# FFN Strassen-Winograd operands: where the second-half sums S1 to S4 and A22 are stored, and the order in which they and the first gate products are formed

A Trainium2 kernel in Tile, reviewed for correctness before it was run.

## The reference

~~~python
import jax, jax.numpy as jnp
from jax import lax
import numpy as np
D_MODEL = 1024
BATCH = 1
SEQ = 1024
DEPTH = 1
CHUNK = 64
Q_BLOCK = 128
MIX_WIDTH = D_MODEL
RW_HEADS = 8
RW_HEAD_DIM = 64
RW_WIDTH = RW_HEADS * RW_HEAD_DIM
RW_DECAY_LORA = 64
RW_AAA_LORA = 64
RW_GATE_LORA = 128
RW_GN_EPS = 64e-5
MLA_HEADS = 4
MLA_NOPE_DIM = 64
MLA_ROPE_DIM = 32
MLA_V_DIM = 64
MLA_QK_DIM = MLA_NOPE_DIM + MLA_ROPE_DIM
MLA_Q_RANK = 256
MLA_KV_RANK = 128
MLA_WIDTH = MLA_HEADS * MLA_V_DIM
ROPE_THETA = 10000.0
SB_HEADS = 4
SB_HEAD_DIM = 64
SB_WIDTH = SB_HEADS * SB_HEAD_DIM
FFN_HIDDEN = -(-8 * D_MODEL // (3 * 256)) * 256
NORM_EPS = 1e-6
NEG_INF = -1e30
RW_SPLITS = (RW_WIDTH, RW_WIDTH, RW_WIDTH, RW_DECAY_LORA, RW_AAA_LORA, RW_GATE_LORA)
RW_COLS = sum(RW_SPLITS)
REST_SPLITS = (MLA_Q_RANK, MLA_KV_RANK, MLA_ROPE_DIM, SB_WIDTH, SB_WIDTH, SB_WIDTH)
IN_COLS = RW_COLS + sum(REST_SPLITS)
kernel_name = "hybrid_rwkv7_mla_stickbreak_trunk"
def _split_points(sizes):
    return [int(v) for v in np.cumsum(sizes)[:-1]]
def rms_norm(x, g):
    xf = x.astype(jnp.float32)
    y = xf * lax.rsqrt(jnp.mean(xf * xf, axis=-1, keepdims=True) + NORM_EPS)
    return (y * g.astype(jnp.float32)).astype(x.dtype)
def token_shift(p, mu):
    prev = jnp.pad(p, ((0, 0), (1, 0), (0, 0)))[:, :-1]
    return p + mu * (prev - p)
def to_heads(t, n_heads):
    B, T, C = t.shape
    return t.reshape(B, T, n_heads, C // n_heads).transpose(0, 2, 1, 3)
def from_heads(t):
    B, H, T, d = t.shape
    return t.transpose(0, 2, 1, 3).reshape(B, T, H * d)
def rotary_tables(positions):
    inv_freq = ROPE_THETA ** (-jnp.arange(0, MLA_ROPE_DIM, 2, dtype=jnp.float32) / MLA_ROPE_DIM)
    ang = positions.astype(jnp.float32)[..., None] * inv_freq
    return jnp.cos(ang)[:, :, None, :], jnp.sin(ang)[:, :, None, :]
def apply_rotary(x, cos, sin):
    xf = x.astype(jnp.float32)
    x1, x2 = jnp.split(xf, 2, axis=-1)
    return jnp.concatenate([x1 * cos - x2 * sin, x1 * sin + x2 * cos], axis=-1).astype(x.dtype)
def rwkv7_time_mix(r, k, v, wd, ad, gd, w_up, w0, a_up, a0, g_up, k_k, k_a, r_k, ln_g, ln_b):
    B, T, _ = r.shape
    f32 = jnp.float32
    w = -jax.nn.softplus(-(w0 + jnp.tanh(wd) @ w_up)) - 0.5
    decay = jnp.exp(-jnp.exp(w.astype(f32)))
    a = jax.nn.sigmoid(a0 + ad @ a_up)
    g = jax.nn.sigmoid(gd) @ g_up
    heads = lambda t: t.reshape(B, T, RW_HEADS, RW_HEAD_DIM).astype(f32)
    kk = heads(k * k_k)
    kk = kk * lax.rsqrt(jnp.sum(kk * kk, axis=-1, keepdims=True) + 1e-12)
    k = k * (1 + (a - 1) * k_a)
    rh, kh, vh, wh, ah = heads(r), heads(k), heads(v), heads(decay), heads(a)
    a_vec = -kk
    b_vec = kk * ah
    def step(S, inp):
        r_t, w_t, k_t, v_t, a_t, b_t = inp
        sa = jnp.einsum('bhij,bhj->bhi', S, a_t)
        S = S * w_t[:, :, None, :] + sa[..., None] * b_t[:, :, None, :] + v_t[..., None] * k_t[:, :, None, :]
        return S, jnp.einsum('bhij,bhj->bhi', S, r_t)
    seq = tuple(jnp.swapaxes(t, 0, 1) for t in (rh, wh, kh, vh, a_vec, b_vec))
    S0 = jnp.zeros((B, RW_HEADS, RW_HEAD_DIM, RW_HEAD_DIM), f32)
    _, y = lax.scan(step, S0, seq)
    y = jnp.swapaxes(y, 0, 1)
    mu = jnp.mean(y, axis=-1, keepdims=True)
    var = jnp.mean(jnp.square(y - mu), axis=-1, keepdims=True)
    y = ((y - mu) * lax.rsqrt(var + RW_GN_EPS)).reshape(B, T, RW_WIDTH) * ln_g.astype(f32) + ln_b.astype(f32)
    bonus = jnp.sum(rh * kh * r_k.astype(f32), axis=-1, keepdims=True) * vh
    y = y + bonus.reshape(B, T, RW_WIDTH)
    return (y * g.astype(f32)).astype(r.dtype)
def chunk_causal_softmax_attention(q, k, v, scale):
    B, H, T, dk = q.shape
    nb = T // Q_BLOCK
    qb = jnp.moveaxis(q.reshape(B, H, nb, Q_BLOCK, dk), 2, 0)
    k_chunk = jnp.arange(T) // CHUNK
    def one_block(args):
        q_blk, i = args
        q_chunk = (i * Q_BLOCK + jnp.arange(Q_BLOCK)) // CHUNK
        s = jnp.einsum('bhqd,bhkd->bhqk', q_blk, k).astype(jnp.float32) * scale
        s = jnp.where(k_chunk[None, :] <= q_chunk[:, None], s, NEG_INF)
        p = jax.nn.softmax(s, axis=-1).astype(v.dtype)
        return jnp.einsum('bhqk,bhkd->bhqd', p, v)
    out = lax.map(one_block, (qb, jnp.arange(nb)))
    return jnp.moveaxis(out, 0, 2).reshape(B, H, T, v.shape[-1])
def stick_breaking_attention(q, k, v):
    B, H, T, d = q.shape
    nb = T // Q_BLOCK
    qb = jnp.moveaxis(q.reshape(B, H, nb, Q_BLOCK, d), 2, 0)
    k_pos = jnp.arange(T)
    scale = d ** -0.5
    def one_block(args):
        q_blk, i = args
        q_pos = i * Q_BLOCK + jnp.arange(Q_BLOCK)
        strict = k_pos[None, :] < q_pos[:, None]
        z = jnp.einsum('bhqd,bhkd->bhqk', q_blk, k).astype(jnp.float32) * scale
        log_stay = jnp.where(strict, jax.nn.log_sigmoid(-z), 0.0)
        shifted = jnp.pad(log_stay[..., 1:], ((0, 0), (0, 0), (0, 0), (0, 1)))
        log_after = lax.cumsum(shifted, axis=3, reverse=True)
        w = jnp.where(strict, jnp.exp(jax.nn.log_sigmoid(z) + log_after), 0.0)
        return jnp.einsum('bhqk,bhkd->bhqd', w.astype(v.dtype), v)
    out = lax.map(one_block, (qb, jnp.arange(nb)))
    return jnp.moveaxis(out, 0, 2).reshape(B, H, T, d)
def setup_inputs(seed: int = 0) -> dict:
    key = jax.random.key(seed)
    ks = iter(jax.random.split(key, 32))
    f32 = jnp.float32
    L = DEPTH
    def nrm(shape, scale):
        return jax.random.normal(next(ks), shape, f32) * scale
    def gain(shape):
        return 1.0 + nrm(shape, 0.02)
    x = jax.random.normal(next(ks), (BATCH, SEQ, D_MODEL), f32)
    offsets = jax.random.randint(next(ks), (BATCH, 1), 0, 8192, dtype=jnp.int32)
    positions = offsets + jnp.arange(SEQ, dtype=jnp.int32)[None, :]
    return {
        "x": x,
        "positions": positions,
        "attn_norm_g": gain((L, D_MODEL)),
        "w_in": nrm((L, D_MODEL, IN_COLS), D_MODEL ** -0.5),
        "rw_shift_mu": jax.random.uniform(next(ks), (L, RW_COLS), f32),
        "rw_w_up": nrm((L, RW_DECAY_LORA, RW_WIDTH), 0.5 * RW_DECAY_LORA ** -0.5),
        "rw_w0": jax.random.uniform(next(ks), (L, RW_WIDTH), f32, -6.0, 0.0),
        "rw_a_up": nrm((L, RW_AAA_LORA, RW_WIDTH), RW_AAA_LORA ** -0.5),
        "rw_a0": nrm((L, RW_WIDTH), 0.1),
        "rw_g_up": nrm((L, RW_GATE_LORA, RW_WIDTH), RW_GATE_LORA ** -0.5),
        "rw_k_k": 0.85 + nrm((L, RW_WIDTH), 0.02),
        "rw_k_a": gain((L, RW_WIDTH)),
        "rw_r_k": nrm((L, RW_HEADS, RW_HEAD_DIM), 0.1),
        "rw_ln_g": gain((L, RW_WIDTH)),
        "rw_ln_b": nrm((L, RW_WIDTH), 0.02),
        "mla_cq_norm_g": gain((L, MLA_Q_RANK)),
        "mla_ckv_norm_g": gain((L, MLA_KV_RANK)),
        "mla_w_uq": nrm((L, MLA_Q_RANK, MLA_HEADS * MLA_QK_DIM), MLA_Q_RANK ** -0.5),
        "mla_w_ukv": nrm((L, MLA_KV_RANK, MLA_HEADS * (MLA_NOPE_DIM + MLA_V_DIM)), MLA_KV_RANK ** -0.5),
        "mla_q_norm_g": gain((L, MLA_QK_DIM)),
        "mla_k_norm_g": gain((L, MLA_QK_DIM)),
        "w_o": nrm((L, MIX_WIDTH, D_MODEL), MIX_WIDTH ** -0.5),
        "ffn_norm_g": gain((L, D_MODEL)),
        "ffn_w_gate": nrm((L, D_MODEL, FFN_HIDDEN), D_MODEL ** -0.5),
        "ffn_w_up": nrm((L, D_MODEL, FFN_HIDDEN), D_MODEL ** -0.5),
        "ffn_w_down": nrm((L, FFN_HIDDEN, D_MODEL), FFN_HIDDEN ** -0.5),
    }
def reference(x, positions, attn_norm_g, w_in, rw_shift_mu, rw_w_up, rw_w0, rw_a_up, rw_a0, rw_g_up,
              rw_k_k, rw_k_a, rw_r_k, rw_ln_g, rw_ln_b, mla_cq_norm_g, mla_ckv_norm_g, mla_w_uq, mla_w_ukv,
              mla_q_norm_g, mla_k_norm_g, w_o, ffn_norm_g, ffn_w_gate, ffn_w_up, ffn_w_down):
    B, T, _ = x.shape
    cos, sin = rotary_tables(positions)
    rw_pts = _split_points(RW_SPLITS)
    rest_pts = _split_points(REST_SPLITS)
    for l in range(DEPTH):
        h = rms_norm(x, attn_norm_g[l]) @ w_in[l]
        rw_cols = token_shift(h[..., :RW_COLS], rw_shift_mu[l])
        r, k, v, wd, ad, gd = jnp.split(rw_cols, rw_pts, axis=-1)
        c_q, c_kv, k_rope, sb_q, sb_k, sb_v = jnp.split(h[..., RW_COLS:], rest_pts, axis=-1)
        y_rw = rwkv7_time_mix(r, k, v, wd, ad, gd, rw_w_up[l], rw_w0[l], rw_a_up[l], rw_a0[l], rw_g_up[l],
                              rw_k_k[l], rw_k_a[l], rw_r_k[l], rw_ln_g[l], rw_ln_b[l])
        q = (rms_norm(c_q, mla_cq_norm_g[l]) @ mla_w_uq[l]).reshape(B, T, MLA_HEADS, MLA_QK_DIM)
        kv = (rms_norm(c_kv, mla_ckv_norm_g[l]) @ mla_w_ukv[l]).reshape(B, T, MLA_HEADS, MLA_NOPE_DIM + MLA_V_DIM)
        k_nope, v_mla = jnp.split(kv, [MLA_NOPE_DIM], axis=-1)
        k_full = jnp.concatenate(
            [k_nope, jnp.broadcast_to(k_rope[:, :, None, :], (B, T, MLA_HEADS, MLA_ROPE_DIM))], axis=-1)
        q = rms_norm(q, mla_q_norm_g[l])
        k_full = rms_norm(k_full, mla_k_norm_g[l])
        q = jnp.concatenate([q[..., :MLA_NOPE_DIM], apply_rotary(q[..., MLA_NOPE_DIM:], cos, sin)], axis=-1)
        k_full = jnp.concatenate(
            [k_full[..., :MLA_NOPE_DIM], apply_rotary(k_full[..., MLA_NOPE_DIM:], cos, sin)], axis=-1)
        o_mla = chunk_causal_softmax_attention(
            q.transpose(0, 2, 1, 3), k_full.transpose(0, 2, 1, 3), v_mla.transpose(0, 2, 1, 3),
            MLA_QK_DIM ** -0.5)
        y_mla = from_heads(o_mla)
        o_sb = stick_breaking_attention(to_heads(sb_q, SB_HEADS), to_heads(sb_k, SB_HEADS), to_heads(sb_v, SB_HEADS))
        y_sb = from_heads(o_sb)
        mixed = jnp.concatenate([y_rw, y_mla.astype(y_rw.dtype), y_sb.astype(y_rw.dtype)], axis=-1)
        x = x + (mixed @ w_o[l]).astype(x.dtype)
        hn = rms_norm(x, ffn_norm_g[l])
        x = x + ((jax.nn.silu(hn @ ffn_w_gate[l]) * (hn @ ffn_w_up[l])) @ ffn_w_down[l]).astype(x.dtype)
    return x
_drawn_inputs = setup_inputs
def setup_inputs(seed=0):
    import zlib
    import numpy as np
    out = dict(_drawn_inputs(seed))
    spreads = {}
    factors = {'attn_norm_g': 3.396,
     'rw_w_up': 6.223,
     'rw_a0': 4.268,
     'rw_k_k': 60.808,
     'rw_k_a': 6.794,
     'rw_ln_g': 60.16,
     'rw_ln_b': 62.704,
     'mla_cq_norm_g': 8.0,
     'mla_ckv_norm_g': 8.0,
     'mla_q_norm_g': 8.0,
     'mla_k_norm_g': 8.0,
     'ffn_norm_g': 18.755}
    for name, (base, spread) in spreads.items():
        noise = np.random.default_rng([zlib.crc32(name.encode()), seed]).standard_normal(out[name].shape)
        drawn = base * np.exp(spread * noise) if base else spread * noise
        out[name] = __import__('jax').numpy.asarray(drawn.astype(out[name].dtype))
    for name, factor in factors.items():
        out[name] = (out[name] * factor).astype(out[name].dtype)
    return out
~~~

## The kernel before

This version deadlocked:

~~~text
DeadlockException: Deadlock detected!
Tile rffn_w_up0_8349 (needed by I-8350, InstDMACopy from kernel.py::1063) is waiting for a slot of tag 'sf' of pool 'qg' (bufs=3); all of that tag's slots are held by A22f_7434, S1f_7432, S3f_7433.
Tile rffn_w_gate4_9391 (needed by I-9392, InstDMACopy from kernel.py::1063) is waiting for a slot of tag 'rw' of pool 'qg' (bufs=1); all of that tag's slots are held by rffn_w_gate2_8799.
If the tiles on a line above must be live at the same time, raise bufs= for their tag or give some of them another tag.
  line 1269, in kernel: with _tile.TileContext(nc, schedule_with_timeline_sim=True) as tc:
~~~

Parts that the change does not touch are left out, as marked.

~~~python
import math
from contextlib import ExitStack
import concourse.bass as bass
import concourse.tile as tile
from concourse import mybir
from concourse.masks import make_identity
from concourse._compat import with_exitstack
F32 = mybir.dt.float32
F32R = mybir.dt.float32r
BF16 = mybir.dt.bfloat16
I32 = mybir.dt.int32
AF = mybir.ActivationFunctionType
ALU = mybir.AluOpType
AX = mybir.AxisListType
PSUM = bass.MemoryType.PSUM
DRAM = bass.MemoryType.DRAM
P = 128
T = 1024
D = 1024
NT = T // P
ND = D // P
HALF = 512
L = 64
NCH = T // L
RWW = 512
RWH = 8
IN_COLS = 2976
FFN = 2816
NF = FFN // P
C_CQ, C_CKV, C_KR, C_SQ, C_SK, C_SV = 1792, 2048, 2176, 2208, 2464, 2720
KAPPA = math.exp(-0.5)
NEG = -(2.0 ** 100)
MLA_SCALE = 96 ** -0.5
SB_SCALE = 64 ** -0.5
INV_FREQ = [1.0, 0.5623413324356079, 0.3162277638912201, 0.17782793939113617, 0.10000000149011612,
# ... lines 36 to 48 left out
def trunk_kernel(ctx: ExitStack, tc: tile.TileContext, a: dict, out: bass.AP):
    nc = tc.nc
    cp = ctx.enter_context(tc.tile_pool(name="cp", bufs=1))
    xp = ctx.enter_context(tc.tile_pool(name="xp", bufs=8))
    wp_cm = tc.tile_pool(name="wp", bufs=2, reuse_waits="tile")
    wp = wp_cm.__enter__()
    dr = ctx.enter_context(tc.tile_pool(name="dr", bufs=1, space=DRAM))
    psum = {}
    def psum_pool(name, **tags):
        if "cm" in psum:
            psum["cm"].__exit__(None, None, None)
        psum["cm"] = tc.tile_pool(name=name, bufs=1, space=PSUM, reuse_waits="tile")
        psum["pool"] = psum["cm"].__enter__()
        psum["tags"] = tags
    def bank(name, tag="b"):
        return psum["pool"].tile([P, HALF], F32, tag=tag, bufs=psum["tags"][tag], name=name)
# ... lines 65 to 67 left out
    LNEXP = "natural_log_exp_and_others"
# ... lines 69 to 73 left out
    bias_n = cp.tile([P, 6], F32, name="bias_n")
    ident = cp.tile([P, P], F32, name="ident")
# ... lines 76 to 79 left out
    gB = cp.tile([P, D], F32, tag="gB", name="gB_attn")
    nc.gpsimd.dma_start(gB, a["attn_norm_g"][0].partition_broadcast(P))
    posi = cp.tile([P, NT], I32, name="posi")
    cosT = cp.tile([P, NT, 16], F32, name="cosT")
    sinT = cp.tile([P, NT, 16], F32, name="sinT")
    kr = cp.tile([P, NT, 32], F32, name="kr")
    vec = cp.tile([P, N_ROWS], F32, name="vec")
    omu = cp.tile([P, 14], F32, name="omu")
    oka = cp.tile([P, 4], F32, name="oka")
    nwa = cp.tile([P, 8], F32, name="nwa")
    def vcol(r):
        return vec[:, r : r + 1]
    d_a = dr.tile([RWH, NCH, L, L], F32, name="d_a")
    d_ch = dr.tile([NCH, P, 4 * RWW], F32, name="d_ch")
# ... lines 94 to 96 left out
    d_v = dr.tile([T, RWW], F32, name="d_v")
    d_pl = dr.tile([RWW, NCH], F32, name="d_pl")
    d_x1t = dr.tile([RWH * NCH, L // 2, L // 2], F32, name="d_x1t")
    d_bv = dr.tile([4, P, T], F32, name="d_bv")
    d_sg = dr.tile([2, P, T], F32, name="d_sg")
    d_sq = dr.tile([4, P, T], F32, name="d_sq")
    d_sk = dr.tile([4, P, T], F32, name="d_sk")
    d_sv = dr.tile([4, T, P], F32, name="d_sv")
    d_mq = dr.tile([4, 2, 96, T], F32, name="d_mq")
    d_mk = dr.tile([4, 2, 96, T], F32, name="d_mk")
    d_mv = dr.tile([4, T, P], F32, name="d_mv")
    d_x1 = dr.tile([T, D], F32, name="d_x1")
    d_h = dr.tile([FFN, T], F32, name="d_h")
    def x8(name):
        return xp.tile([P, 4, HALF], F32R, tag="x8", bufs=8, name=name)
    def norm_transpose(pool, xt, gB, dsts, tb, tagp, bufs=2):
        xs = pool.tile([P, D], F32, tag="xs", bufs=bufs, name=f"xs{tagp}{tb}")
        ss = pool.tile([P, 2], F32, tag="ss", bufs=2, name=f"ss{tagp}{tb}")
# ... lines 115 to 119 left out
        for g in range(2):
            pp = bank(f"ptr{tagp}{tb}_{g}")
            for j in range(4):
                nc.tensor.transpose(pp[:, j * P : (j + 1) * P], xs[:, (g * 4 + j) * P : (g * 4 + j + 1) * P], ident)
            pv = pp.rearrange("p (j t) -> p j t", j=4)
            h, l = dsts[0][g], dsts[1][g]
            nc.scalar.activation(h[:, :, o : o + P], pv, AF.Copy)
            tt(nc.vector, l[:, :, o : o + P], pv, raw(h[:, :, o : o + P]), ALU.subtract)
    WMAX = 4 * 288
    def wtiles(name, n):
        r = wp.tile([P, WMAX], F32, tag="wr", bufs=3, name=f"wr_{name}")
        h = wp.tile([P, WMAX], F32R, tag="wh", bufs=2, name=f"wh_{name}")
        l = wp.tile([P, WMAX], F32R, tag="wl", bufs=2, name=f"wl_{name}")
        return r[:, 0:n], h[:, 0:n], l[:, 0:n]
    def wsplit(r, h, l):
        nc.scalar.activation(h, r, AF.Copy)
        tt(nc.gpsimd, l, r, raw(h), ALU.subtract)
    def load_split(src_ap, c, name):
        n = src_ap.shape[1] * c
# ... lines 139 to 164 left out
    with tc.tile_pool(name="p0", bufs=2, reuse_waits="tile") as p0:
        xin = []
        for tb in range(NT):
            xt = p0.tile([P, D], F32, tag="xin", bufs=NT, name=f"xin{tb}")
# ... lines 169 to 172 left out
        def row_vectors():
            rows = p0.tile([N_ROWS, P], F32, name="rows")
# ... lines 175 to 192 left out
    identb = cp.tile([P, P], BF16, name="identb")
    nc.gpsimd.tensor_copy(identb, ident)
    sb_mask = cp.tile([P, P], BF16, name="sb_mask")
    nc.gpsimd.memset(sb_mask, NEG)
    nc.gpsimd.affine_select(sb_mask, sb_mask, pattern=[[1, P]], compare_op=ALU.is_ge, fill=0.0, base=0, channel_multiplier=-1)
    ch_mask = cp.tile([P, P], BF16, name="ch_mask")
    nc.gpsimd.memset(ch_mask, 0.0)
    nc.gpsimd.memset(ch_mask[0:64, 64:128], NEG)
    car = cp.tile([P, 14], F32, name="car")
# ... lines 202 to 211 left out
    sp_cm = tc.tile_pool(name="sp", bufs=1)
    sp = sp_cm.__enter__()
    def stg(name, dt=F32R):
        return sp.tile([P, T], dt, tag="stg", bufs=4, name=name)
    def rows_vhl(pool, name):
        return sp.tile([P, 4, 2, 64], F32R, tag="vhl", bufs=2, name=name)
# ... lines 218 to 228 left out
    def kv_rows(kvw, tb):
# ... lines 230 to 237 left out
        nc.scalar.activation(vhl[:, :, 0, :], ov, AF.Copy)
        tt(nc.vector, vhl[:, :, 1, :], ov, raw(vhl[:, :, 0, :]), ALU.subtract)
        nc.sync.dma_start(d_sv[:, tb * P : (tb + 1) * P, :].rearrange("h t d -> t h d"), raw(vhl).rearrange("p h s d -> p h (s d)"))
    def sb_block(c0, dst, blk, nm):
        os_ = inproj_cols(c0 + blk * P, f"{nm}{blk}")
        h, l = stg(f"sth{nm}{blk}"), stg(f"stl{nm}{blk}")
        for hf in range(2):
            ts_ = slice(hf * HALF, (hf + 1) * HALF)
            nc.scalar.activation(h[:, ts_], os_[hf], AF.Copy)
            tt(nc.vector, l[:, ts_], os_[hf], raw(h[:, ts_]), ALU.subtract)
        for e in range(2):
            nc.sync.dma_start(dst[2 * blk + e, 0:64, :], raw(h)[e * 64 : e * 64 + 64, :])
            nc.sync.dma_start(dst[2 * blk + e, 64:128, :], raw(l)[e * 64 : e * 64 + 64, :])
    with tc.tile_pool(name="qa", bufs=1) as qa:
        onesblk = qa.tile([P, P], F32, name="onesblk")
# ... lines 253 to 255 left out
        cent = qa.tile([P, P], F32, name="cent")
        nc.vector.scalar_tensor_tensor(cent, onesblk, -1.0 / 64, ident, op0=ALU.mult, op1=ALU.add)
        gmask = qa.tile([P, P], F32, name="gmask")
# ... lines 259 to 263 left out
        rst = qa.tile([P, 8, 65], F32, name="rst")
        nc.gpsimd.memset(rst, 1.0)
        nc.gpsimd.memset(rst[:, :, 0:1], 0.0)
        sge = [qa.tile([P, 8, 65], F32, name=f"sge{i}") for i in range(2)]
        for t_ in sge:
            nc.gpsimd.memset(t_[:, :, 0:1], 0.0)
        plt = qa.tile([P, 4, NCH], F32, name="plt")
        lor = wp.tile([P, WMAX], F32, tag="wr", bufs=3, name="lor")[:, 0:RWW]
        nc.gpsimd.dma_start(lor[0:64, :], a["rw_w_up"][0])
        nc.gpsimd.dma_start(lor[64:128, :], a["rw_a_up"][0])
        lorh = qa.tile([P, RWW], F32R, name="lorh")
        lorl = qa.tile([P, RWW], F32R, name="lorl")
        wsplit(lor, lorh, lorl)
        wah = qa.tile([P, T], F32R, name="wah")
        wal = qa.tile([P, T], F32R, name="wal")
        def h2(name, tag, bufs=1):
            return qa.tile([P, HALF], F32, tag=tag, bufs=bufs, name=name)
        def ch8(ap):
            return ap.rearrange("p (c t) -> p c t", t=L)
        def wdad():
# ... lines 284 to 286 left out
            for hf in range(2):
                ts_ = slice(hf * HALF, (hf + 1) * HALF)
                nc.scalar.activation(wa[hf][0:64, :], wa[hf][0:64, :], AF.Tanh)
                nc.scalar.activation(wah[:, ts_], wa[hf], AF.Copy)
                tt(nc.vector, wal[:, ts_], wa[hf], raw(wah[:, ts_]), ALU.subtract)
            use_ln_exp()
        def lora(pr, hf, e, name):
# ... lines 294 to 297 left out
        KRV = [[None] * 3 for _ in range(4)]
# ... lines 299 to 308 left out
        def s1(pr, hf):
# ... lines 310 to 319 left out
            cs = qa.tile([P, 8, 65], F32, tag="cs", name=f"cs{n}")
            nc.vector.tensor_tensor_scan(cs.rearrange("p c t -> p (c t)"), rst.rearrange("p c t -> p (c t)"),
                                         sg.rearrange("p c t -> p (c t)"), 0.0, op0=ALU.mult, op1=ALU.add)
            Pe = qa.tile([P, 8, 65], F32, tag="Pe", bufs=2, name=f"Pe{n}")
# ... lines 324 to 328 left out
        def s2(pr, hf):
# ... lines 330 to 339 left out
            AR = qa.tile([P, 8, 2, L], F32, tag="AR", bufs=2, name=f"AR{n}")
            BK = qa.tile([P, 8, 2, L], F32, tag="BK", bufs=2, name=f"BK{n}")
# ... lines 342 to 354 left out
        def s3(pr, hf):
# ... lines 356 to 358 left out
            for q in range(2):
                c0 = hf * 8 + q * 4
                for e in range(2):
# ... lines 362 to 366 left out
                    gs = qa.tile([P, 4, P], F32, tag="gs", bufs=2, name=f"gs{n}_{e}{q}")
# ... lines 368 to 376 left out
            st = qa.tile([P, 4, P], F32, tag="st", bufs=2, name=f"vs{n}")
# ... lines 378 to 383 left out
            for q in range(2):
# ... lines 385 to 388 left out
                st = qa.tile([P, 4, P], F32, tag="st", bufs=2, name=f"bks{n}_{q}")
# ... lines 390 to 393 left out
        def rotary():
            nc.gpsimd.dma_start(posi, a["positions"][0].rearrange("(b p) -> p b", p=P))
            ivf = qa.tile([P, 16], F32, name="ivf")
            for i, f in enumerate(INV_FREQ):
                nc.gpsimd.memset(ivf[:, i : i + 1], f)
            posf = qa.tile([P, NT], F32, name="posf")
# ... lines 400 to 402 left out
            MAGIC = 1.5 * 2.0 ** 23
# ... lines 404 to 463 left out
    def bg_sb(c0, dst, blk, nm):
        h, l = stg(f"sth{nm}{blk}"), stg(f"stl{nm}{blk}")
        def consume(hf, o):
            ts_ = slice(hf * HALF, (hf + 1) * HALF)
            nc.scalar.activation(h[:, ts_], o, AF.Copy)
            tt(nc.vector, l[:, ts_], o, raw(h[:, ts_]), ALU.subtract)
        yield from bg_inproj(c0 + blk * P, f"{nm}{blk}", consume)
        for e in range(2):
            nc.sync.dma_start(dst[2 * blk + e, 0:64, :], raw(h)[e * 64 : e * 64 + 64, :])
            nc.sync.dma_start(dst[2 * blk + e, 64:128, :], raw(l)[e * 64 : e * 64 + 64, :])
    HB = L // 2
    NQ = 2
    qi_cm = tc.tile_pool(name="qi", bufs=1, side="right", reuse_waits="tile")
    qi = qi_cm.__enter__()
    left, fin = {}, {}
    def pool_left(key, name):
        left[key + "_cm"] = tc.tile_pool(name=name, bufs=1, reuse_waits="tile")
# ... lines 481 to 486 left out
    TT = qi.tile([P, 2, HB, HB], F32, name="TT")
    XB = qi.tile([P, 2, HB, HB], F32, name="XB")
    zb = cp.tile([P, D], F32, tag="gB", name="zb")[0:HB, 0 : NCH * HB].rearrange("p (c t) -> p c t", t=HB)
# ... lines 490 to 495 left out
    def inverse_steps(j0, j1):
        for j in range(j0, j1, -1):
            w = HB - j
            tms = [qi.tile([P, 256], F32, tag=f"TM{b}", bufs=1, name=f"TM{b}_{j}")[:, 0 : j * w].rearrange("p (a b) -> p a b", b=w)
# ... lines 500 to 515 left out
    hb = {(tag, g): qi.tile([P, NCH, HB], F32, name=f"{tag}{g}") for tag in ("a21", "x11", "x22", "mgr", "mgm") for g in range(2)}
# ... lines 517 to 535 left out
    uqh = qb.tile([P, 2, 384], F32R, name="uqh")
    uql = qb.tile([P, 2, 384], F32R, name="uql")
    ukvh = qb.tile([P, 512], F32R, name="ukvh")
    ukvl = qb.tile([P, 512], F32R, name="ukvl")
    g32 = qb.tile([P, 2, 32], F32, name="g32")
    gcol = qb.tile([P, 2], F32, name="gcol")
    def mla_weights():
        uq = wp.tile([P, WMAX], F32, tag="wr", bufs=3, name="uq")[:, 0:768]
        nc.sync.dma_start(uq.rearrange("p (d c) -> p d c", d=2), a["mla_w_uq"][0].rearrange("(d p) c -> p d c", p=P))
        wsplit(uq, uqh.rearrange("p d c -> p (d c)"), uql.rearrange("p d c -> p (d c)"))
        ukv = wp.tile([P, WMAX], F32, tag="wr", bufs=3, name="ukv")[:, 0:512]
# ... lines 547 to 553 left out
    def bg_latent(c0, gr, name, i):
        if i == 0:
            h, l = stg(f"cth{name}"), stg(f"ctl{name}")
        else:
            h, l = (qb.tile([P, T], F32R, tag=f"lat{q}", bufs=1, name=f"ct{q}{name}") for q in range(2))
        s = qb.tile([P, T], F32, tag="cts", bufs=2, name=f"cts{name}")
        def consume(hf, o):
            ts_ = slice(hf * HALF, (hf + 1) * HALF)
            nc.scalar.activation(h[:, ts_], o, AF.Copy, scale=vcol(gr))
            nc.vector.scalar_tensor_tensor(l[:, ts_], o, vcol(gr), raw(h[:, ts_]), op0=ALU.mult, op1=ALU.subtract)
            nc.scalar.activation(s[:, ts_], o, AF.Square)
        yield from bg_inproj(c0, name, consume)
        lat[name] = (h, l, s)
    def latent_rstd(sqs, n, name):
# ... lines 568 to 571 left out
        r = qb.tile([P, NT], F32, name=f"rst_{name}")
# ... lines 573 to 575 left out
    def head_norm(X, gi, nm, q):
        Xh = X.rearrange("p b h d -> p (b h) d")
        nb = NQ * 4
        sq = qb.tile([P, nb, 96], F32, tag="sqh", bufs=1, name=f"sqh{nm}{q}")
        nc.scalar.activation(sq, Xh, AF.Square)
        rs_ = qb.tile([P, nb], F32, tag="rsh", bufs=2, name=f"rsh{nm}{q}")
# ... lines 582 to 588 left out
        tm = [qb.tile([P, NQ, 4, 16], F32, tag=f"rt{i}", bufs=1, name=f"rt{i}{nm}{q}") for i in range(4)]
        for i, (x_, c_) in enumerate(((x1, ct), (x2, sn), (x1, sn), (x2, ct))):
            tt(nc.gpsimd, tm[i], x_, c_, ALU.mult)
        tt(nc.gpsimd, x1, tm[0], tm[1], ALU.subtract)
        tt(nc.gpsimd, x2, tm[2], tm[3], ALU.add)
    def head_out(X, gi, dst, nm, q, h0):
# ... lines 595 to 599 left out
        t_ = qo.tile([96, 2, 2, NQ * P], F32R, tag="tq", bufs=2, name=f"tq{nm}{q}{h0}")
        ov = o[0:96, :].rearrange("p (e t) -> p e t", e=2)
        nc.scalar.activation(t_[:, :, 0], ov, AF.Copy, scale=gcol[0:96, gi : gi + 1])
        nc.vector.scalar_tensor_tensor(t_[:, :, 1], ov, gcol[0:96, gi : gi + 1], raw(t_[:, :, 0]), op0=ALU.mult, op1=ALU.subtract)
        nc.sync.dma_start(dst[h0 : h0 + 2, :, :, q * NQ * P : (q + 1) * NQ * P].rearrange("h s d t -> d (h s) t"),
                          raw(t_).rearrange("p h s t -> p (h s) t"))
    def q_up(q):
        X = qb.tile([P, NQ, 4, 96], F32, tag="QK", bufs=2, name=f"Q{q}")
# ... lines 608 to 617 left out
    def kv_up(q):
        X = qb.tile([P, NQ, 4, 96], F32, tag="QK", bufs=2, name=f"Kt{q}")
        ch, cl, _ = lat["ckv"]
        rk = lat["rkv"]
        for j in range(NQ):
# ... lines 623 to 631 left out
            nc.vector.scalar_tensor_tensor(vhl[:, :, 1, :], ov[:, :, 64:128], rk[:, tb : tb + 1], raw(vhl[:, :, 0, :]),
                                           op0=ALU.mult, op1=ALU.subtract)
            nc.sync.dma_start(d_mv[:, tb * P : (tb + 1) * P, :].rearrange("h t d -> t h d"),
                              raw(vhl).rearrange("p h s d -> p h (s d)"))
# ... lines 636 to 638 left out
    def gd_in(hf, o):
        if hf == 0:
            g_ = qb.tile([P, T], F32, tag="cts", bufs=2, name="gds")
# ... lines 642 to 699 left out
    def background():
# ... lines 701 to 710 left out
        fin["cm"] = tc.tile_pool(name="qs", bufs=1, side="right", reuse_waits="tile")
        qs = fin["qs"] = fin["cm"].__enter__()
        gup = wp.tile([P, WMAX], F32, tag="wr", bufs=3, name="gup")[:, 0:RWW]
        nc.sync.dma_start(gup, a["rw_g_up"][0])
        fin["g"] = [qs.tile([P, RWW], F32R, name=f"gup{x}") for x in "hl"]
        wsplit(gup, *fin["g"])
        yield from bg_attend()
    def av_tasks(W, vt, j, name, dst, e):
        nb = 2 * j + 2
        st = {}
        def transposes(g):
# ... lines 722 to 728 left out
            wh = left["qc"].tile([P, HALF], F32R, tag="t2", bufs=5, name=f"wth{name}{g}")
            wl = left["qc"].tile([P, HALF], F32R, tag="t2", bufs=5, name=f"wtl{name}{g}")
            for lo, hi in (((0, 256), (384, 512)) if last else ((0, 512),)):
                nc.scalar.activation(wh[:, lo:hi], o[:, lo:hi], AF.Copy)
                tt(nc.vector, wl[:, lo:hi], o[:, lo:hi], raw(wh[:, lo:hi]), ALU.subtract)
            st[g] = (wh, wl)
            return 0.43
        def products(g):
# ... lines 737 to 751 left out
            if g == 0:
                tmp = left["qc"].tile([64, 256], F32, tag="avt", bufs=2, name=f"avt{name}")
# ... lines 754 to 764 left out
    def mix_out(y, blk, j):
# ... lines 766 to 768 left out
        nc.scalar.activation(h, ys, AF.Copy)
        tt(nc.gpsimd, l, ys, raw(h), ALU.subtract)
    def big(name):
        return left["qe"].tile([P, T + 1], F32, tag="big", bufs=5, name=name)
    def spans(n):
        return [(k0, min(n, k0 + HALF)) for k0 in range(0, n, HALF)]
    def sb_weights(h, i, tl, W):
        QS, KH, KL = tl
# ... lines 777 to 793 left out
    def mla_weights_of(h, i, tl, W):
# ... lines 795 to 797 left out
        mx = left["qc"].tile([P, 8], F32, tag="mx", bufs=4, name=f"mx{h}_{i}")
# ... lines 799 to 823 left out
    def head_tile(odd, i, name):
        if odd:
            if i == 3:
                return cp.tile([P, T], F32R, tag="gB", name=name)
            return wp.tile([P, WMAX], F32R, tag="wr", bufs=3, name=name)[:, 0:T]
        return wp.tile([P, WMAX], F32R, tag="wh" if i < 2 else "wl", bufs=2, name=name)[:, 0:T]
# ... lines 830 to 847 left out
    def head_values(H):
        if H not in values and H < 8:
            vt = values[H] = left["qc"].tile([P, NT, P], F32R, tag="vt", bufs=2, name=f"vt{H}")
            nc.sync.dma_start(raw(vt), (d_sv, d_mv)[H // 4][H % 4].rearrange("(b p) d -> p b d", p=P))
    def units():
        order = [(H, j) for H in range(6) for j in range(4)] + [(6, 0), (6, 1), (7, 0), (7, 1), (6, 2), (7, 2), (6, 3), (7, 3)]
        y = None
        for H, j in order:
            if H % 2 == 0 and j == 0:
                y = left["qc"].tile([P, T], F32, tag="y", bufs=2, name=f"y{H}")
# ... lines 858 to 885 left out
    FILL_INV, FILL_OUT, FILL_MG, FILL_END, FILL = 6, 14, 2, 0, 2.1
    SB_POOL, MLA_POOL = (1, 3, 5), (0, 2, 4, 6)
# ... lines 888 to 906 left out
    qr_cm = tc.tile_pool(name="qr", bufs=1, side="right", reuse_waits="tile")
    qr = qr_cm.__enter__()
    PL = qr.tile([64, RWH, NCH], F32, name="PL")
    nc.sync.dma_start(PL, d_pl.rearrange("(h k) c -> k h c", k=64))
    yn4 = [None] * 4
    def chain_loads(c):
        CT = qr.tile([P, 4 * RWW], F32, tag="CT", bufs=2, name=f"CT{c}")
        SU = qr.tile([P, 2, RWW], F32, tag="SU", bufs=2, name=f"SU{c}")
# ... lines 915 to 918 left out
    def chain_step(c):
# ... lines 920 to 922 left out
        CT, SU = state["n"]
# ... lines 924 to 929 left out
        u0 = qr.tile([P, RWW], F32, tag="u0", bufs=1, name=f"u0s{c}")[64:128]
        nc.scalar.activation(u0, o[0:64, :], AF.Copy)
        nxt = chain_loads(c + 1) if c + 1 < NCH else None
        if nxt is not None:
            PS = qr.tile([64, RWW], F32, tag="PS", bufs=1, name=f"PS{c}")
# ... lines 935 to 961 left out
    def f2(name, dt=F32):
        return fin["qs"].tile([P, HALF], dt, tag="f2", bufs=4, name=name)
    def group_rows(tb, y):
        while side:
            fill(0.1)
        yn = qr.tile([P, RWW], F32, tag="yn", bufs=4, name=f"yn{tb}")
        nc.scalar.activation(yn, y, AF.Copy)
        sq = qr.tile([P, HALF], F32, tag="gq", bufs=1, name=f"gnq{tb}")
        nc.scalar.activation(sq, y, AF.Square)
        if tb % 4 == 0:
            gnv["v"] = qr.tile([P, 4, RWH], F32, tag="gnv", bufs=2, name=f"gnv{tb}")
# ... lines 973 to 981 left out
    def rw_finish(hf, yn4, gv):
# ... lines 983 to 986 left out
        v = gv.rearrange("p a b -> p (a b)")
        rs_, tq = (qr.tile([P, 32], F32, tag=f"gnr{i}", bufs=2, name=f"gnr{i}{hf}") for i in range(2))
        nc.vector.tensor_scalar(v, v, 1.0 / 64, 64e-5, op0=ALU.mult, op1=ALU.add)
        rsqrt(v, rs_, tq)
        for j in range(4):
            yv = yn4[j].rearrange("p (h v) -> p h v", h=RWH)
            tt(nc.vector, yv, yv, rs_[:, j * 8 : (j + 1) * 8][:, :, None].to_broadcast([P, RWH, 64]), ALU.mult)
        yield 0.5
        sg = qs.tile([P, 2, HALF], F32R, tag="sg", bufs=1, name=f"sg{hf}")
        yts = [f2(f"yt{hf}{pr}") for pr in range(4)]
        for pr in range(4):
            nc.scalar.dma_start(yts[pr], d_bv[pr, :, ts_])
        nc.scalar.dma_start(raw(sg), d_sg[:, :, ts_].rearrange("s p t -> p s t"))
        yield 0.5
        for pr in range(4):
            cs, yt = slice(pr * P, (pr + 1) * P), yts[pr]
            o = bank(f"yt{hf}{pr}")
            for j in range(4):
                nc.tensor.transpose(o[:, j * P : (j + 1) * P], yn4[j][:, cs], ident)
            nc.vector.scalar_tensor_tensor(yt, o, vcol(R_LNG + pr), yt, op0=ALU.mult, op1=ALU.add)
            og = bank(f"gg{hf}{pr}")
            mm3(og, guph[:, cs], gupl[:, cs], sg[:, 0], sg[:, 1], True, True)
            nc.vector.scalar_tensor_tensor(yt, yt, vcol(R_LNB + pr), og, op0=ALU.add, op1=ALU.mult)
            h, l = mix[hf][0][0][:, pr, :], mix[hf][1][0][:, pr, :]
            nc.scalar.activation(h, yt, AF.Copy)
            tt(nc.gpsimd, l, yt, raw(h), ALU.subtract)
            yield 1.4
    for c in range(NCH):
        chain_step(c)
    for _ in side.pop():
        fill(1)
    fin["cm"].__exit__(None, None, None)
    qr_cm.__exit__(None, None, None)
    qd_cm = tc.tile_pool(name="qd", bufs=1, side="right", reuse_waits="tile")
    qd = qd_cm.__enter__()
    def wo_load(pool, nh, raws):
        ws = []
        for d in range(0, ND, 2):
            h = pool.tile([P, 2, HALF], F32R, tag="woh", bufs=4, name=f"woh{nh}{d}")
            l = pool.tile([P, 2, HALF], F32R, tag="wol", bufs=4, name=f"wol{nh}{d}")
            r = raws(d)
            nc.sync.dma_start(r.rearrange("p (d c) -> p d c", d=2),
                              a["w_o"][0, d * P : (d + 2) * P, nh * HALF : (nh + 1) * HALF].rearrange("(d p) c -> p d c", p=P))
            wsplit(r, h.rearrange("p d c -> p (d c)"), l.rearrange("p d c -> p (d c)"))
            ws.append((h, l))
        return ws
    fill(10)
    wo0 = wo_load(qd, 0, lambda d: wp.tile([P, WMAX], F32, tag="wr", bufs=3, name=f"wor0{d}")[:, 0 : 2 * HALF])
    fill(1000)
    pool_close("qe")
    pool_close("qc")
    wp_cm.__exit__(None, None, None)
    psum_pool("ps_c", b=8)
    gB2 = cp.tile([P, D], F32, tag="gB", name="gB_ffn")
    nc.sync.dma_start(gB2, a["ffn_norm_g"][0].partition_broadcast(P))
    use_ln_exp()
    qg_cm = tc.tile_pool(name="qg", bufs=1, reuse_waits="tile")
    qg = qg_cm.__enter__()
    def raw8(name, tag):
        return qg.tile([P, 4 * HALF], F32, tag=tag, bufs=1 if tag == "rw" else 3, name=name)
    A11, A12 = [[None, None] for _ in range(2)]
    S1f, S3f, A22f = (raw8(n, "sf").rearrange("p (d t) -> p d t", d=4) for n in ("S1f", "S3f", "A22f"))
    operand = {}
    count = [0]
    def next_raw(name):
        count[0] += 1
        return raw8(name, "rw" if count[0] % 4 == 1 else "sf")
    def split512(src, name):
        h, l = (left["qw"].tile([P, HALF], F32R, tag="bw", bufs=12, name=f"{x}_{name}") for x in "hl")
        hv, lv = (t_.rearrange("p (d c) -> p d c", d=src.shape[1]) if len(src.shape) == 3 else t_ for t_ in (h, l))
        nc.scalar.activation(hv, src, AF.Copy)
        tt(nc.gpsimd, lv, src, raw(hv), ALU.subtract)
        return h, l
    def pair_weights(wn, jj):
        r = next_raw(f"r{wn}{jj}")
        rv = r.rearrange("p (d c) -> p d c", d=8)
        nc.sync.dma_start(rv, a[wn][0, :, jj * 256 : (jj + 1) * 256].rearrange("(d p) c -> p d c", p=P))
        B = [[rv[:, 4 * i : 4 * i + 4, k * P : (k + 1) * P] for k in range(2)] for i in range(2)]
        Ts = {}
        def T(i):
            if i not in Ts:
                x, y = {1: lambda: (B[0][1], B[0][0]), 2: lambda: (B[1][1], T(1)), 3: lambda: (B[1][1], B[0][1]),
                        4: lambda: (B[1][0], T(2))}[i]()
                t_ = left["qw"].tile([P, 4, P], F32, tag="ts", bufs=3, name=f"T{i}{wn}{jj}")
                tt(nc.vector, t_, x, y, ALU.subtract)
                Ts[i] = t_
            return Ts[i]
        def get(p):
            src = {1: lambda: B[0][0], 2: lambda: B[1][0], 3: lambda: B[1][1], 4: lambda: T(4), 5: lambda: T(1),
                   6: lambda: T(2), 7: lambda: T(3)}[p]()
            return split512(src, f"{wn}{jj}_{p}")
        return get
    def staged(name):
        return left["qw"].tile([P, HALF], F32, tag="cc", bufs=3, name=name)
    def seven(wn, jj, order, dst):
        get = pair_weights(wn, jj)
        n = f"{wn[6:]}{jj}"
        M = {}
        for p in order:
            h, l = (t_.rearrange("p (d c) -> p d c", d=4) for t_ in get(p))
            xh, xl = operand[p]
            o = M[p] = bank(f"P{p}{n}")
            for d in range(4):
                mm3(o, h[:, d, :], l[:, d, :], xh[:, d, :], xl[:, d, :], d == 0, d == 3)
            yield
            if p == 1:
                c1 = staged(f"c1{n}")
                nc.scalar.activation(c1, o, AF.Copy)
            elif p == 2:
                tt(nc.vector, dst[0][0], c1, o, ALU.add)
            elif p == 6:
                tt(nc.vector, c1, c1, o, ALU.add)
            if p in (6, 7) and 6 in M and 7 in M:
                tt(nc.vector, dst[0][1], c1, M[7], ALU.add)
                tt(nc.vector, dst[1][1], dst[0][1], M[5], ALU.add)
                tt(nc.vector, c1, c1, M[5], ALU.add)
        tt(nc.vector, dst[1][0], c1, M[3], ALU.add)
        tt(nc.vector, dst[0][1], dst[0][1], M[4], ALU.add)
    ORDER, ORDER0 = (1, 2, 6, 5, 7, 3, 4), (1, 2, 5, 7, 4, 6, 3)
    with tc.tile_pool(name="q5", bufs=1, reuse_waits="tile") as q5:
        xa, ssa = [], []
        wo = [wo0, None]
        def half_square(x, name):
            junk = q5.tile([P, HALF], F32, tag="jk", bufs=1, name=f"jk{name}")
            s = q5.tile([P, 1], F32, tag="ss" + name[0], bufs=NT if name[0] == "a" else 3, name=f"ss{name}")
            nc.scalar.activation(junk, x, AF.Square, accum_out=s)
            return s
        def norm_parts(tb, xb):
            o_ = slice((tb % 4) * P, (tb % 4) * P + P)
            s = half_square(xb, f"b{tb}")
            nc.scalar.activation(s, s, AF.Ln, scale=1.0 / D, bias=ssa[tb])
            nc.scalar.activation(s, s, AF.Exp, scale=-0.5)
            for g, xh in enumerate((xa[tb], xb)):
                xs = q5.tile([P, HALF], F32, tag="xs", bufs=2, name=f"xs{tb}{g}")
                nc.vector.scalar_tensor_tensor(xs, xh, s, gB2[:, g * HALF : (g + 1) * HALF], op0=ALU.mult, op1=ALU.mult)
                pp = bank(f"ptrf{tb}_{g}")
                for j in range(4):
                    nc.tensor.transpose(pp[:, j * P : (j + 1) * P], xs[:, j * P : (j + 1) * P], ident)
                pv = pp.rearrange("p (j t) -> p j t", j=4)
                if tb < 4:
                    h, l = (A11, A12)[g]
                    nc.scalar.activation(h[:, :, o_], pv, AF.Copy)
                    tt(nc.vector, l[:, :, o_], pv, raw(h[:, :, o_]), ALU.subtract)
                elif g == 0:
                    nc.scalar.activation(S1f[:, :, o_], pv, AF.Copy)
                    tt(nc.vector, S3f[:, :, o_], raw(A11[0][:, :, o_]), pv, ALU.subtract)
                    tt(nc.gpsimd, S3f[:, :, o_], S3f[:, :, o_], raw(A11[1][:, :, o_]), ALU.add)
                else:
                    nc.scalar.activation(A22f[:, :, o_], pv, AF.Copy)
                    tt(nc.vector, S1f[:, :, o_], S1f[:, :, o_], pv, ALU.add)
                    tt(nc.gpsimd, S2f[:, :, o_], S1f[:, :, o_], raw(A11[0][:, :, o_]), ALU.subtract)
                    tt(nc.gpsimd, S2f[:, :, o_], S2f[:, :, o_], raw(A11[1][:, :, o_]), ALU.subtract)
        last = None
        for nh in range(2):
            ns = slice(nh * HALF, (nh + 1) * HALF)
            if nh == 1:
                A11, A12 = ([x8(f"A1{i}{s}") for s in "hl"] for i in (1, 2))
                operand.update({1: A11, 2: A12})
                qd_cm.__exit__(None, None, None)
                qw_cm = tc.tile_pool(name="qw", bufs=1, side="right", reuse_waits="tile")
                left["qw"] = qw_cm.__enter__()
                hid0 = [[None, None], [None, None]]
                gate0 = seven("ffn_w_gate", 0, ORDER0, hid0)
            for tb in range(NT):
                if (nh, tb) == (1, 4):
                    S2f = q5.tile([P, 4, HALF], F32, name="S2f")
                xr = q5.tile([P, HALF], F32, tag="xa" if nh == 0 else "xb", bufs=NT if nh == 0 else 2, name=f"xr{tb}{nh}")
                nc.sync.dma_start(xr, a["x"][0, tb * P : (tb + 1) * P, ns])
                if nh == 0 and tb == 0:
                    rws = {}
                    def wo_raw(d):
                        if d % 4 == 0:
                            rws["r"] = raw8(f"wor1{d}", "rw")
                        return rws["r"][:, d % 4 * HALF : (d % 4 + 2) * HALF]
                    wo[1] = wo_load(q5, 1, wo_raw)
                hf, s_ = tb // 4, slice((tb % 4) * P, (tb % 4) * P + P)
                o = bank(f"wo{tb}{nh}")
                for d in range(ND):
                    mm3(o, mix[hf][0][d // 4][:, d % 4, s_], mix[hf][1][d // 4][:, d % 4, s_],
                        wo[nh][d // 2][0][:, d % 2, :], wo[nh][d // 2][1][:, d % 2, :], d == 0, d == ND - 1)
                tt(nc.vector, xr, o, xr, ALU.add)
                nc.sync.dma_start(d_x1[tb * P : (tb + 1) * P, ns], xr)
                if nh == 0:
                    xa.append(xr)
                    s = half_square(xr, f"a{tb}")
                    nc.vector.tensor_scalar(s, s, 1.0 / D, 1e-6, op0=ALU.mult, op1=ALU.add)
                    ssa.append(s)
                else:
                    if tb:
                        norm_parts(tb - 1, last)
                    last = xr
        next(gate0)
        norm_parts(NT - 1, last)
        next(gate0)
    with tc.tile_pool(name="q6", bufs=1, reuse_waits="tile") as q6:
        def sum_split(f, name):
            t_ = [q6.tile([P, 4, HALF], F32R, tag="sum", bufs=6, name=f"{name}{x}") for x in "hl"]
            for k in (slice(0, 2), slice(2, 4)):
                nc.scalar.activation(t_[0][:, k], f[:, k], AF.Copy)
                tt(nc.vector, t_[1][:, k], f[:, k], raw(t_[0][:, k]), ALU.subtract)
            return t_
        def to_x8(f, name, eng):
            t_ = [x8(f"{name}{x}") for x in "hl"]
            for k in (slice(0, 2), slice(2, 4)):
                nc.scalar.activation(t_[0][:, k], f[:, k], AF.Copy)
                tt(eng, t_[1][:, k], f[:, k], raw(t_[0][:, k]), ALU.subtract)
            return t_
        operand[5] = sum_split(S1f, "S1")
        operand[7] = sum_split(S3f, "S3")
        S4f = S1f
        for k in (slice(0, 2), slice(2, 4)):
            tt(nc.gpsimd, S4f[:, k], raw(A12[0][:, k]), S2f[:, k], ALU.subtract)
            tt(nc.gpsimd, S4f[:, k], S4f[:, k], raw(A12[1][:, k]), ALU.add)
        operand[4] = sum_split(A22f, "A22")
        operand[6] = to_x8(S2f, "S2", nc.vector)
        operand[3] = to_x8(S4f, "S4", nc.vector)
        def quads(name, tag, bufs):
            return [[q6.tile([P, HALF], F32, tag=tag, bufs=bufs, name=f"{name}{f}{hf}") for hf in range(2)] for f in range(2)]
        for jj in range(NF // 2):
            hid, up = quads(f"hid{jj}", "hid", 6), quads(f"up{jj}", "up", 4)
            if jj == 0:
                for f in range(2):
                    hid0[f][:] = hid[f]
            for _ in gate0 if jj == 0 else seven("ffn_w_gate", jj, ORDER, hid):
                pass
            qs_ = [(f, hf) for f in range(2) for hf in range(2)]
            for f, hf in qs_:
                nc.scalar.activation(hid[f][hf], hid[f][hf], AF.Silu)
            for _ in seven("ffn_w_up", jj, ORDER, up):
                pass
            for f, hf in qs_:
                tt(nc.gpsimd, hid[f][hf], hid[f][hf], up[f][hf], ALU.mult)
                nc.sync.dma_start(d_h[(2 * jj + f) * P : (2 * jj + f + 1) * P, hf * HALF : (hf + 1) * HALF], hid[f][hf])
        for hf in range(2):
            acc = [[bank(f"fd{hf}{tb}{nh}") for nh in range(2)] for tb in range(4)]
            for k in range(NF):
                if k % 4 == 0:
                    nk = min(4, NF - k)
                    hr = next_raw(f"hr{hf}{k}").rearrange("p (k t) -> p k t", k=4)
                    nc.sync.dma_start(hr[:, 0:nk], d_h[k * P : (k + nk) * P, hf * HALF : (hf + 1) * HALF].rearrange("(k p) t -> p k t", p=P))
                if k % 2 == 0:
                    wr = next_raw(f"dr{hf}{k}").rearrange("p (k c) -> p k c", k=2)
                    nc.sync.dma_start(wr, a["ffn_w_down"][0, k * P : (k + 2) * P, :].rearrange("(k p) c -> p k c", p=P))
                wh, wl = (q6.tile([P, 4, HALF], F32R, tag="sum", bufs=6, name=f"d{x}{hf}{k}") for x in "hl") if k % 2 == 0 else (wh, wl)
                k2 = slice(k % 2 * 2, k % 2 * 2 + 2)
                wsplit(wr[:, k % 2].rearrange("p (n c) -> p n c", n=2), wh[:, k2], wl[:, k2])
                ops = (*split512(hr[:, k % 4], f"h{hf}{k}"), wh[:, k2], wl[:, k2])
                if k == NF - 2:
                    before = ops
                    continue
                both = [(NF - 2, before), (NF - 1, ops)] if k == NF - 1 else [(k, ops)]
                for tb in range(4):
                    s_ = slice(tb * P, (tb + 1) * P)
                    for nh in range(2):
                        for kk, (hh, hl, dh, dl) in both:
                            mm3(acc[tb][nh], hh[:, s_], hl[:, s_], dh[:, nh], dl[:, nh], kk == 0, kk == NF - 1)
            for tb in range(4):
                for nh in range(2):
                    r0, ns = (hf * 4 + tb) * P, slice(nh * HALF, (nh + 1) * HALF)
                    xr = q6.tile([P, HALF], F32, tag="hid", bufs=6, name=f"xo{hf}{tb}{nh}")
                    nc.sync.dma_start(xr, d_x1[r0 : r0 + P, ns])
                    tt(nc.vector, xr, xr, acc[tb][nh], ALU.add)
                    nc.sync.dma_start(out[0, r0 : r0 + P, ns], xr)
    qw_cm.__exit__(None, None, None)
    qg_cm.__exit__(None, None, None)
    psum["cm"].__exit__(None, None, None)
_INS = ["x", "positions", "attn_norm_g", "w_in", "rw_shift_mu", "rw_w_up", "rw_w0", "rw_a_up", "rw_a0", "rw_g_up", "rw_k_k", "rw_k_a",
        "rw_r_k", "rw_ln_g", "rw_ln_b", "mla_cq_norm_g", "mla_ckv_norm_g", "mla_w_uq", "mla_w_ukv", "mla_q_norm_g", "mla_k_norm_g",
        "w_o", "ffn_norm_g", "ffn_w_gate", "ffn_w_up", "ffn_w_down"]
def kernel(**inputs):
    import numpy as _np
    import concourse.bacc as _bacc
    import concourse.tile as _tile
    from concourse import mybir as _mybir
    from concourse.bass_utils import run_bass_kernel_spmd as _run
    nc = _bacc.Bacc("TRN2", target_bir_lowering=False, num_devices=1)
    arrays, args = {}, {}
    for name in _INS:
        arr = _np.ascontiguousarray(inputs[name])
        arrays[f"in_{name}_dram"] = arr
        args[name] = nc.dram_tensor(f"in_{name}_dram", arr.shape, _mybir.dt.from_np(arr.dtype), kind="ExternalInput").ap()
    out = nc.dram_tensor("out_0_dram", (1, T, D), F32, kind="ExternalOutput").ap()
# ... lines 1269 to 1273 left out
~~~

## The change

The feed-forward layer computes each pair of gate and up column blocks with seven Winograd products over four quadrants of the normalized activations. The change moves S2 out of the short-lived `q5` pool into the third `sf` slot of `qg`. S3 is no longer built block by block; it is recovered afterwards as A22 − S2, written over S1, and S4 is then written over S2. The splits are reordered to 5, 4, 7, 6, 3, and the first gate's product order `ORDER0` follows them, so that the three raw slots come free for the weight stream.

~~~diff
--- before.py
+++ after.py
@@ -1044,9 +1044,9 @@
     qg = qg_cm.__enter__()
     def raw8(name, tag):
         return qg.tile([P, 4 * HALF], F32, tag=tag, bufs=1 if tag == "rw" else 3, name=name)
     A11, A12 = [[None, None] for _ in range(2)]
-    S1f, S3f, A22f = (raw8(n, "sf").rearrange("p (d t) -> p d t", d=4) for n in ("S1f", "S3f", "A22f"))
+    S1f, A22f, S2f = (raw8(n, "sf").rearrange("p (d t) -> p d t", d=4) for n in ("S1f", "A22f", "S2f"))
     operand = {}
     count = [0]
     def next_raw(name):
         count[0] += 1
@@ -1101,9 +1101,9 @@
                 tt(nc.vector, dst[1][1], dst[0][1], M[5], ALU.add)
                 tt(nc.vector, c1, c1, M[5], ALU.add)
         tt(nc.vector, dst[1][0], c1, M[3], ALU.add)
         tt(nc.vector, dst[0][1], dst[0][1], M[4], ALU.add)
-    ORDER, ORDER0 = (1, 2, 6, 5, 7, 3, 4), (1, 2, 5, 7, 4, 6, 3)
+    ORDER, ORDER0 = (1, 2, 6, 5, 7, 3, 4), (1, 2, 5, 4, 7, 6, 3)
     with tc.tile_pool(name="q5", bufs=1, reuse_waits="tile") as q5:
         xa, ssa = [], []
         wo = [wo0, None]
         def half_square(x, name):
@@ -1128,10 +1128,8 @@
                     nc.scalar.activation(h[:, :, o_], pv, AF.Copy)
                     tt(nc.vector, l[:, :, o_], pv, raw(h[:, :, o_]), ALU.subtract)
                 elif g == 0:
                     nc.scalar.activation(S1f[:, :, o_], pv, AF.Copy)
-                    tt(nc.vector, S3f[:, :, o_], raw(A11[0][:, :, o_]), pv, ALU.subtract)
-                    tt(nc.gpsimd, S3f[:, :, o_], S3f[:, :, o_], raw(A11[1][:, :, o_]), ALU.add)
                 else:
                     nc.scalar.activation(A22f[:, :, o_], pv, AF.Copy)
                     tt(nc.vector, S1f[:, :, o_], S1f[:, :, o_], pv, ALU.add)
                     tt(nc.gpsimd, S2f[:, :, o_], S1f[:, :, o_], raw(A11[0][:, :, o_]), ALU.subtract)
@@ -1147,10 +1145,8 @@
                 left["qw"] = qw_cm.__enter__()
                 hid0 = [[None, None], [None, None]]
                 gate0 = seven("ffn_w_gate", 0, ORDER0, hid0)
             for tb in range(NT):
-                if (nh, tb) == (1, 4):
-                    S2f = q5.tile([P, 4, HALF], F32, name="S2f")
                 xr = q5.tile([P, HALF], F32, tag="xa" if nh == 0 else "xb", bufs=NT if nh == 0 else 2, name=f"xr{tb}{nh}")
                 nc.sync.dma_start(xr, a["x"][0, tb * P : (tb + 1) * P, ns])
                 if nh == 0 and tb == 0:
                     rws = {}
@@ -1191,15 +1187,16 @@
                 nc.scalar.activation(t_[0][:, k], f[:, k], AF.Copy)
                 tt(eng, t_[1][:, k], f[:, k], raw(t_[0][:, k]), ALU.subtract)
             return t_
         operand[5] = sum_split(S1f, "S1")
+        operand[4] = sum_split(A22f, "A22")
+        S3f, S4f = S1f, S2f
+        tt(nc.vector, S3f, A22f, S2f, ALU.subtract)
         operand[7] = sum_split(S3f, "S3")
-        S4f = S1f
+        operand[6] = to_x8(S2f, "S2", nc.vector)
         for k in (slice(0, 2), slice(2, 4)):
             tt(nc.gpsimd, S4f[:, k], raw(A12[0][:, k]), S2f[:, k], ALU.subtract)
             tt(nc.gpsimd, S4f[:, k], S4f[:, k], raw(A12[1][:, k]), ALU.add)
-        operand[4] = sum_split(A22f, "A22")
-        operand[6] = to_x8(S2f, "S2", nc.vector)
         operand[3] = to_x8(S4f, "S4", nc.vector)
         def quads(name, tag, bufs):
             return [[q6.tile([P, HALF], F32, tag=tag, bufs=bufs, name=f"{name}{f}{hf}") for hf in range(2)] for f in range(2)]
         for jj in range(NF // 2):
~~~

## The check

The check is the build for the chip, then a run in the instruction-level simulator with its race detector on. The run must end, and the outputs must be finite and agree with the reference within bounds. The ways it can end:

A. it passes
B. a data race: two accesses to the same memory (SBUF, PSUM or DRAM) that nothing orders, a PSUM bank conflict among them
C. a semaphore race: a wait that different increments can meet, or an increment or clear that is not ordered with a wait and can change what the wait sees
D. deadlock or hang: instructions wait on each other for ever, whether the build finds the cycle, the simulator stops, or the run times out
E. NaN or inf turns up in an output or on the way
F. wrong values: finite, but they differ from the reference by more than the check allows
G. a read of memory that was never written or still holds another tile's data, or an access out of bounds
H. the build refuses the kernel: no space, an operand or instruction that the hardware rules do not allow, or a check of the builder such as low-precision accumulation
I. the chip stops the program with an error

## The review, before the run

**Old cycle.** `S2f` was a `q5` tile, but it was read after `q5` closed. The `sum` tiles of `q6` reuse the `q5` space (`reuse_waits="tile"`). If an S1 split tile lies over `S2f`, it waits for S2f's release. That release waits for the S4 write into S1f, which waits for the S1 split to have read S1f. This fits the report: all three `sf` tiles are stuck and `rffn_w_up0` waits. After the change no `q5` tile is used outside its block: xa, xb, xs, ss, `jk` and `wo[1]` all end by `norm_parts(NT - 1, last)`.

**Tag `sf`, 3 slots.** First writes come in the order S1f, A22f, S2f, in `norm_parts(4)`. The last uses are:
- A22f: `tt(nc.vector, S3f, A22f, S2f, ALU.subtract)`.
- S1f: the S3 split.
- S2f: the S4 split.

All three precede the `rffn_w_up0` load in program order, and none needs a later weight tile.

**Tag `rw`, 1 slot.** It holds the two wor1 tiles, then counts 1, 5, 9 and so on. Gate 0's raw tile ends with p=3, before gate 2 is written. In the down phase a raw tile lives for at most three counts, and `rw` recurs every four.

**Other slots, in program order.**
- `sum`: S1, A22 and S3 pairs make 6 of 6. They stay for all eleven jj and are free before the `d` tiles.
- `x8`: A11, A12, S2 and S4 pairs make 8 of 8. S2 and S4 come after the last use of `mix`. The A11 and A12 tiles may have to wait for `mix[0]`, which ends with wo3. By then at most ptrf0 and ptrf1 hold four of the eight banks. The old report shows the schedule already got past this point.
- `ts`, 3 slots, new ORDER0: T1, T2, T4, then T3. T1 is dead once p=5 is split and T2 is formed, so T3 fits while T2 waits for p=6.
- `bw`: two per product, 12 slots. `cc`: one per `seven`.
- Banks: at p=6, M5, M4, M7 and M6 are live; p=3 adds one. That is well under 8. The down phase uses exactly 8.

Apart from that wait of the A11 and A12 tiles for `mix[0]`, with first writes in code order inside each tag, the earliest unfinished instruction can obtain its slot.

**In-place reuse.** S3f over S1f is a write after the ACT and DVE reads of the S1 split. S4f over S2f follows both the S3 subtraction and `to_x8(S2f, ...)`. The aliases are views of the same tiles, so Tile sees and orders these hazards. The GpSimd subtraction reads and writes the same element positions.

**Algebra.** S2 = A21 + A22 − A11, so A22 − S2 = A11 − A21 = S3. S4 = A12 − S2 still reads S2 before replacing it. In `seven`, p=6 now finds M5, M4 and M7 present: U3 = c1 + M7, C22 = U3 + M5, c1 = U2 + M5, then M3 and M4 are added. T4 = B21 − T2 carries the sign that makes `+ M[4]` correct. `operand[4]` is set before gate0 resumes.

**Initialisation and shapes.** tb 4 to 7 write four 128-column slices of S1f, A22f and S2f, so all 512 columns are defined before the whole-tile subtraction. `S2f` is bound before `norm_parts` runs. `hid0[f][:] = hid[f]` fills the destinations before p=2 uses them.

**Space.** `q5` shrinks by 8 KiB per partition, and `qg`, `q6` and `qw` keep their sizes.

**Numerics.** S3 carries a few more fp32 roundings than the direct form, around 1e-7 of the operand size. This is small.

**Least trust.** The handover from `q5` to `q6`, with gate0 suspended across it, deserves the least trust. The former build stopped there, so nothing later was ever scheduled or simulated.

Chances: A 82%, B 3%, C 1%, D 6%, E 1%, F 3%, G 1%, H 2%, I 1%.

Forecast: A.

## The result

The version passed the check.

## Why

**What the runs settle.** The version before stopped in the build, and this one passed. Several things changed at once: the place of S2, the removal of the separate S3 tile, the order of the splits, and `ORDER0`. The two runs do not show which of them was needed.

**The old deadlock.** S1f, S3f and A22f are first written in `norm_parts`, inside `q5`. The load of `rffn_w_up0` comes later in code, in the `q6` loop, so the later tile waited for the earlier ones. The three were stuck before their last uses, which are the splits in `q6`.

The gate 4 line is secondary. Gate 2 is loaded before gate 4 and holds the single `rw` slot, and its products come after up 0 in code.

The best account is `S2f = q5.tile(...)`. It was read after `q5` closed, by the S4 write into S1f's bytes. That write had to follow the S1 split. If the S1 split's `sum` tile lay over S2f, it waited for S2f's release, which closes a cycle. The S3 and A22 splits take `sum` tiles after S1's, so all three `sf` tiles would stay held, as reported. The address layout is not printed, so this overlap is an inference.

**Why the slots now suffice.** Tag `sf` has three slots, and `S1f, A22f, S2f` fill them. All three end in the operand code before up 0 is loaded:
- A22f ends at `tt(nc.vector, S3f, A22f, S2f, ALU.subtract)`.
- S1f ends at the S3 split.
- S2f ends at the S4 split.

No `q5` tile is used after its block any more. Adding S2f to `sf` while keeping S3f would have asked for four live tiles in three slots, and S2f's first write in `norm_parts(4)` would have had to wait until one of the other three was released (not run).

The outputs of the splits fit too. S1, A22 and S3 take six of the six `sum` slots. A11, A12, S2 and S4 take eight of the eight `x8` slots once `mix` is finished.

**Why the bytes are right.** S3 replaces S1 only after `operand[5] = sum_split(S1f, "S1")`. S4 replaces S2 only after the S3 subtraction and `operand[6] = to_x8(S2f, "S2", nc.vector)`. The aliases are views of the same tiles, so Tile orders each write after the earlier reads.

Code order is what carries the meaning here. Moving the S4 loop above the S3 line would give A22 − S4. Moving it above `to_x8` would make operand 6 equal to S4. Both would be correctly synchronised wrong values (not run).

**Why the numbers are right.** S2 = A21 + A22 − A11, so A22 − S2 = A11 − A21, which is the old S3. The roundings differ slightly, and the check accepted them.

**The new product order.** With `ORDER0` = 1, 2, 5, 4, 7, 6, 3, the test `6 in M and 7 in M` first holds at p=6. M5 is already present there, and M3 and M4 are added after the loop. The temporaries come as T1, T2, T4, T3 in three `ts` slots. T3 can take T1's slot, because T1 has been split for p=5 and used for T2 by then.

Every operand is assigned before gate0 resumes. By reading, the old `ORDER0` would therefore also give right values here (not run).

## On a chip

The pass gives no speed on a chip, and no chip run is shown. By the Trainium skill's SBUF page, a VectorE instruction with two SBUF inputs contends with a GpSimd instruction that reads SBUF. The new whole-tile S3 subtraction and a GpSimd subtraction of a weight split (`split512`) that runs at the same time may therefore delay one another, which costs time and not correctness. The S2 and S4 subtractions on GpSimd are ordered against it through S2f's bytes.

## The review in hindsight

The forecast was right. Three steps decided it: no `q5` tile is used outside its block any more, each `sf` tile's last use precedes the up 0 load, and A22 − S2 = A11 − A21 with S4 written only after S2's last readers. The account of the old cycle was kept conditional ("If an S1 split tile lies over `S2f`"), which suits the evidence.

One sentence overreaches: "The former build stopped there, so nothing later was ever scheduled or simulated." The report says that `rffn_w_gate2` held the `rw` slot, and that load comes after up 0 in code. Gate 0's raw tile had therefore already been released, which needs its p=3 split. That split uses the 13th and 14th `bw` tiles of 12 slots, so the matmuls of at least one earlier product, most likely product 1, had been placed as well. The report thus closes more than the review drew from it: not only A11's slots but at least one product was already past. The later work that was in truth untested was the down phase and most of the gate and up products.

## What to carry to other kernels

When a tile is read after its pool's block has closed, check whether a tile of the next pool can lie over it, and whether that tile's writer must run before the old tile's last reader. In a deadlock report, find why the earliest holder cannot end before raising the waiter's slot count. When buffers are reused in place under Tile, check the code order of every reader against the overwrite, because the semaphores will faithfully keep a wrong order.
